# A change to a kernel

A Trainium2 kernel in raw Bass. Each change is traced through the code before it is run; then its result is given, and at the end why.

## The inputs

From the reference program:

~~~python
D_MODEL = 1024
BATCH = 1
SEQ = 256
DEPTH = 2
A_HEADS = 8
A_HEAD_DIM = 64
A_ROT_DIM = A_HEAD_DIM // 4
A_WIDTH = A_HEADS * A_HEAD_DIM
MOBA_BLOCK = 256
MOBA_TOPK = 3
MOBA_Q_CHUNK = 16
B_HEADS = 8
B_NOPE_DIM = 64
B_ROPE_DIM = 32
B_QK_DIM = B_NOPE_DIM + B_ROPE_DIM
B_V_DIM = 64
B_WIDTH = B_HEADS * B_V_DIM
B_Q_RANK = 384
B_KV_RANK = 256
ATTN_Q_BLOCK = 128
ROPE_THETA = 500000.0
N_BRANCH = 2
EPS = 1e-6
NEG = -1e30
D_FF = 2816
N_EXPERTS = 8
EXPERT_TOPK = 2
N_DENSE = (DEPTH + 1) // 2
N_MOE = DEPTH // 2
IN_SPLITS = (A_WIDTH, A_WIDTH, A_WIDTH, B_Q_RANK, B_KV_RANK, B_ROPE_DIM, N_BRANCH * D_MODEL)
IN_WIDTH = sum(IN_SPLITS)
SPLIT_IDX = tuple(int(v) for v in np.cumsum(IN_SPLITS)[:-1])
kernel_name = "hybrid_moba_mla_gated_moe_block"
_drawn_inputs = setup_inputs
def setup_inputs(seed: int = 0) -> dict:
    key = jax.random.key(seed)
    ks = jax.random.split(key, 24)
    f32 = jnp.float32
    def w(k, shape, fan_in):
        return jax.random.normal(k, shape, f32) * (fan_in ** -0.5)
    def g(k, shape):
        return 1.0 + 0.1 * jax.random.normal(k, shape, f32)
    return {
        "x": jax.random.normal(ks[0], (BATCH, SEQ, D_MODEL), f32),
        "attn_norm": g(ks[1], (DEPTH, D_MODEL)),
        "w_in": w(ks[2], (DEPTH, D_MODEL, IN_WIDTH), D_MODEL),
        "moba_q_norm": g(ks[3], (DEPTH, A_HEAD_DIM)),
        "moba_k_norm": g(ks[4], (DEPTH, A_HEAD_DIM)),
        "mla_cq_norm": g(ks[5], (DEPTH, B_Q_RANK)),
        "w_uq": w(ks[6], (DEPTH, B_Q_RANK, B_HEADS * B_QK_DIM), B_Q_RANK),
        "mla_ckv_norm": g(ks[7], (DEPTH, B_KV_RANK)),
        "w_ukv": w(ks[8], (DEPTH, B_KV_RANK, B_HEADS * (B_NOPE_DIM + B_V_DIM)), B_KV_RANK),
        "mla_q_norm": g(ks[9], (DEPTH, B_QK_DIM)),
        "mla_k_norm": g(ks[10], (DEPTH, B_QK_DIM)),
        "w_branch_a": w(ks[11], (DEPTH, A_WIDTH, D_MODEL), A_WIDTH),
        "w_branch_b": w(ks[12], (DEPTH, B_WIDTH, D_MODEL), B_WIDTH),
        "w_out": w(ks[13], (DEPTH, D_MODEL, D_MODEL), D_MODEL),
        "ffn_norm": g(ks[14], (DEPTH, D_MODEL)),
        "dense_w_gate_up": w(ks[15], (N_DENSE, D_MODEL, 2 * D_FF), D_MODEL),
        "dense_w_down": w(ks[16], (N_DENSE, D_FF, D_MODEL), D_FF),
        "router_w": w(ks[17], (N_MOE, D_MODEL, N_EXPERTS), D_MODEL),
        "expert_w_gate_up": w(ks[18], (N_MOE, N_EXPERTS, D_MODEL, 2 * D_FF), D_MODEL),
        "expert_w_down": w(ks[19], (N_MOE, N_EXPERTS, D_FF, D_MODEL), D_FF),
    }
def setup_inputs(seed=0):
    import zlib
    import numpy as np
    out = dict(_drawn_inputs(seed))
    spreads = {}
    factors = {}
    for name, (base, spread) in spreads.items():
        noise = np.random.default_rng([zlib.crc32(name.encode()), seed]).standard_normal(out[name].shape)
        drawn = base * np.exp(spread * noise) if base else spread * noise
        out[name] = __import__('jax').numpy.asarray(drawn.astype(out[name].dtype))
    for name, factor in factors.items():
        out[name] = (out[name] * factor).astype(out[name].dtype)
    return out
~~~

## The kernel

This version passes the check below. Parts that the changes do not touch are left out, as marked.

~~~python
import math
from contextlib import ExitStack
import numpy as np
import concourse.bass as bass
from concourse import mybir
F32 = mybir.dt.float32
F32R = mybir.dt.float32r
I32 = mybir.dt.int32
BF16 = mybir.dt.bfloat16
ALU = mybir.AluOpType
ACT = mybir.ActivationFunctionType
AX_X = mybir.AxisListType.X
P = 128
D = 1024
T = 256
NT = T // P
DT = D // P
# ... lines 18 to 31 left out
NEXP, TOPK = 8, 2
CAP = 96
PASSES = -(-T // CAP)
# ... lines 35 to 46 left out
B_PIECES = {k: slice((0, 4, 6)[k - 2], (4, 6, 8)[k - 2]) if k < 5 else slice(0) for k in range(2, 16)}
STRIPS = 4
STRIP = P // STRIPS
GROUPS = CAP // STRIP
GROUPS_OF = (3, 3, 3, 3, 3, 2, 2, 2)
G_BEFORE = tuple(sum(GROUPS_OF[:i]) for i in range(NEXP + 1))
LATE_LESS = G_BEFORE[NEXP] - GROUPS * NEXP
LEAST = STRIP * min(GROUPS_OF)
SLOT0 = (0, LEAST, T - CAP)
WIDE = [i for i in range(1, NEXP) if GROUPS_OF[i] == GROUPS]
RANK_OF = {i: r for r, i in enumerate(WIDE + [i for i in range(1, NEXP) if i not in WIDE])}
assert GROUPS_OF[0] == GROUPS and LEAST == CAP - STRIP and SLOT0[1] + CAP >= SLOT0[2]
KT_E = D // P
# ... lines 60 to 65 stand in the diff
DN_UNITS = KT_D * STRIPS // E_BLOCKS
PER_ITEM = PIECES * (KT_E + DN_UNITS)
SLOTS = 12
assert KT_D * STRIP == PIECE and E_BLOCKS * DN_UNITS == KT_D * STRIPS
def gu_no(i, c, b):
# ... lines 71 to 75 left out
def packed_experts(gate_up, down):
    e = gate_up.shape[0]
    g = gate_up.reshape(e, STRIPS, KT_E, STRIP, 2, STRIPS, PIECES, PIECE).transpose(0, 6, 2, 1, 3, 5, 4, 7)
    d = down.reshape(e, STRIPS, PIECES, KT_D, STRIP, STRIPS, QUARTER).transpose(0, 2, 3, 5, 1, 4, 6)
    d = d.reshape(e, PIECES, DN_UNITS, E_BLOCKS, P, QUARTER).transpose(0, 1, 2, 4, 3, 5)
    return np.ascontiguousarray(np.concatenate([g.reshape(e, -1, P, E_UNIT), d.reshape(e, -1, P, E_UNIT)], 1))
def ordinary(i):
    return isinstance(i, int) and i < NEXP
def groups_of(i):
    return GROUPS_OF[i] if ordinary(i) else GROUPS
def groups_before(i):
    return G_BEFORE[i] if ordinary(i) else i * GROUPS + LATE_LESS
def y_place(i, g):
    last = groups_of(i) - 1
    return (7, 0) if g == last else (6, g * QUARTER)
def stage_no(i, c, g):
    if ordinary(i):
        return 2 * G_BEFORE[i] + GROUPS_OF[i] * c + g + 1
    return i * (2 * GROUPS) + (2 * LATE_LESS + GROUPS * c + g + 1)
def stage_ahead(i, c, g):
    if c:
        return stage_no(i, 0, g)
    if ordinary(i):
        return stage_no(i - 1, 1, min(g, GROUPS_OF[i - 1] - 1))
    return i * (2 * GROUPS) + 2 * LATE_LESS
# ... lines 101 to 130 left out
def late_no(i, at, more=0):
# ... lines 132 to 161 left out
        both = lambda a, b: np.concatenate([a, b], 1).reshape(NT, P, rot).transpose(1, 0, 2).reshape(P, NT * rot)
# ... lines 163 to 171 left out
        self.bank, self.fill, self.free, self.done = bank, fill, free, done
# ... lines 173 to 175 left out
    def use(self, bank, evacs=1, fills=1):
# ... lines 177 to 183 left out
def trunk(nc, a, out, h_rows):
# ... lines 185 to 200 left out
        for half in range(2):
# ... lines 202 to 216 left out
                tile["gate", l, k // 4, k % 2] = banks.use(4 + k % 2)
# ... lines 218 to 221 left out
        for half in range(2):
# ... lines 223 to 225 left out
        for t, half in MERGES:
# ... lines 227 to 235 left out
        for half in range(2):
# ... lines 237 to 255 left out
    with ExitStack() as ctx:
        def sb(name, shape, dt=F32):
            return ctx.enter_context(nc.sbuf_tensor(name, shape, dt))
        def sem(name):
            return ctx.enter_context(nc.semaphore(name))
# ... lines 261 to 263 left out
        def over(name, shape, at, dt=F32R):
            return nc.alloc_sbuf_tensor_at(name, shape, dt, offset=at)
        ps = [ctx.enter_context(nc.psum_tensor(f"ps{b}", [P, 512], F32)) for b in range(8)]
        x = sb("x_res", [P, NT, D])
        h = sb("h_scaled", [P, NT, D])
        hT_at, hT_hi = placed("hT_hi", [P, DT, T], F32R)
# ... lines 270 to 279 left out
        MIX_COLS = 20224
        mix_at, mix = placed("mix", [P, MIX_COLS])
# ... lines 282 to 305 left out
        def part(n):
            top[0] += n
            return top[0] - n
# ... lines 309 to 311 left out
        gate = mix[:, o_gate:o_gate + 2 * NT * D].rearrange("p (t c) -> p t c", t=NT)
        sq = [mix[:, o_gate + w * NT * HEADS * B_DIM:o_gate + (w + 1) * NT * HEADS * B_DIM] for w in range(2)]
        o_qka = part(2 * NT * WIDTH)
        qk_a = mix[:, o_qka:o_qka + 2 * NT * WIDTH].rearrange("p (w t c) -> p w t c", w=2, t=NT)
        warm = mix[:, o_qka:o_qka + T].bitcast(BF16)
        o_v = part(2 * NT * WIDTH)
        v = mix[:, o_v:o_v + 2 * NT * WIDTH].rearrange("p (b t c) -> p b t c", b=2, t=NT)
        o_qkb = part(2 * NT * HEADS * B_DIM)
        qk_b = mix[:, o_qkb:o_qkb + 2 * NT * HEADS * B_DIM].rearrange("p (w t c) -> p w t c", w=2, t=NT)
        o_ta = part(4 * 4 * P)
        qkT_a = mix[:, o_ta:o_ta + 4 * 4 * P].rearrange("p (g c) -> p g c", g=4)
        prod = mix[:, o_ta:o_ta + 4 * 512].rearrange("p (t b c) -> p t b c", t=NT, b=2)
        o_tb = part(HEADS * 4 * P)
        qkT_b = mix[:, o_tb:o_tb + HEADS * 4 * P].rearrange("p (g c) -> p g c", g=HEADS)
        assert top[0] <= MIX_COLS, top[0]
        lowT = [over(f"lowT_{n}", [P, 5, T], mix_at + 4 * (o_tb + 5 * T * j)) for j, n in enumerate(("hi", "lo"))]
        yT = [over(f"yT_{n}", [P, DT, T], mix_at + 4 * o_) for n, o_ in (("hi", o_qka), ("lo", o_low))]
        merged = [over(f"merged_{n}", [P, DT, T], mix_at + 4 * (o_tb + DT * T * j)) for j, n in enumerate(("hi", "lo"))]
# ... lines 330 to 333 left out
        pT = mix[:, o_low + 2 * NT * WIDTH:o_low + 2 * NT * WIDTH + 2 * 3 * P].rearrange("p (b c) -> p b c", b=2)
        top[0] = 0
        o = part(NT * 512)
        d_act = mix[:, o:o + NT * 512].rearrange("p (t c) -> p t c", t=NT)
        o = part(NT * 512)
        d_hid = mix[:, o:o + NT * 512].rearrange("p (t c) -> p t c", t=NT)
        d_hidT = [[over(f"d_hidT{b}_{n}", [P, 4, T], mix_at + 4 * part(4 * T)) for n in ("hi", "lo")] for b in range(2)]
        top[0] = 0
        hidT_1_at = part(GROUPS * PIECE)
        o = part(NT * CAP)
        sel = mix[:, o:o + NT * CAP].rearrange("p (t c) -> p t c", t=NT)
        o = part(NT * STRIP)
        meta_w = mix[:, o:o + NT * STRIP].rearrange("p (t c) -> p t c", t=NT)
        o = part(CAP)
        meta_T = mix[:, o:o + CAP]
        o = part(6 * (ITEMS + 2))
# ... lines 350 to 357 stand in the diff
        r128 = [mix[:, o + 128 * j:o + 128 * j + 128].rearrange("p (t e j) -> p t e j", t=NT, e=NEXP) for j in range(2)]
        first_hot = mix[:, o:o + NT * CAP].rearrange("p (t c) -> p t c", t=NT)
        o = part(NEXP * 3)
        counts, ranks, window = (mix[:, o + NEXP * j:o + NEXP * (j + 1)] for j in range(3))
        r49 = [mix[:, o_r128 + 64 * j:o_r128 + 64 * j + 49].rearrange("p (e j) -> p e j", e=NEXP - 1) for j in range(2)]
        o = part(16)
# ... lines 364 to 386 stand in the diff
        first_hi_ready = sem("first_hi_ready")
        first_split = sem("first_split")
        used = sem("used")
        filled = [sem(f"bank{b}_filled") for b in range(8)]
# ... lines 391 to 436 left out
        hid_done = sem("hid_done")
# ... lines 438 to 442 left out
        eT_set = sem("eT_set")
        ffn_col_in = sem("ffn_col_in")
        g_row_in = sem("g_row_in")
        router_set = sem("router_set")
# ... lines 447 to 452 stand in the diff
        meta_now = sem("meta_now")
# ... lines 454 to 460 stand in the diff
        items_known = sem("items_known")
        order_known = sem("order_known")
        first_sel = sem("first_sel")
        warm_set = sem("warm_set")
# ... lines 465 to 467 left out
        def view(b, *shape):
            n = math.prod(shape)
            flat = ps[b][:, 0:n]
            return flat if len(shape) == 1 else flat.rearrange("p (a c) -> p a c", a=shape[0])
# ... lines 472 to 489 left out
        def _(sp):
            def rows(ap):
                return ap.rearrange("(k p) c -> p k c", p=P)
            def beside(ap, piece, g):
                (lo, hi), at = BESIDE[piece], FF_AT[FF - 1] + g * DFF
                return rows(ap[lo * P:hi * P, at:at + FF_W[FF - 1]])
# ... lines 496 to 521 left out
            def load_x(t):
                sp.dma_start(x[:, t, :], a["x"][0, t * P:(t + 1) * P, :]).then_inc(x_in[t], 16)
            def load_constants():
                sp.dma_start(cst[:, P:], a["consts"][:, P:]).then_inc(const_in, 16)
                at = 0
                for w, n in (("moba_q_norm", A_DIM), ("moba_k_norm", A_DIM), ("mla_q_norm", B_DIM), ("mla_k_norm", B_DIM)):
                    sp.dma_start(g_heads[:, :, at:at + n], a[w].partition_broadcast(P)).then_inc(heads_in, 16)
                    at += n
                sp.dma_start(ffn_col[:, :], a["ffn_cols"]).then_inc(ffn_col_in, 16)
                sp.dma_start(router[:, :, :], a["router_w"][0].rearrange("(k p) e -> p k e", p=P)).then_inc(router_in, 16)
            sp.dma_start(cst[:, 0:P], a["consts"][:, 0:P]).then_inc(ident_in, 16)
            load_x(0)
            for u, (kind, x0, x1, _) in enumerate(UNITS):
# ... lines 535 to 539 left out
                if u >= RAW:
                    sp.wait_ge(split, u - RAW + 1)
                if kind == "gu" and x0 == FF - 1:
                    for g in range(2):
                        sp.dma_start(one_of_two(raw[r], x1, g), beside(a["dense_w_gate_up"][0], x1, g)).then_inc(raw_in[r], 16)
                else:
                    k, c, src = source(kind, x0, x1)
                    sp.dma_start(raw[r][:, 0:k * c].rearrange("p (k c) -> p k c", k=k), rows(src)).then_inc(raw_in[r], 16)
            def filled_(*key):
                t_ = tile[key]
                sp.wait_ge(filled[t_.bank], t_.fill)
            def first_free(n):
# ... lines 552 to 557 left out
                elif n in (2, 3):
                    sp.wait_ge(split, NU + n - 3)
                elif n == 4:
                    t_ = tile["mT", DEPTH - 1, 1, 1]
                    sp.wait_ge(drained[t_.bank], t_.done)
                    sp.dma_start(g_row, a["ffn_norm"][DEPTH - 1].partition_broadcast(P)).then_inc(g_row_in, 16)
                elif n == 6:
                    sp.wait_ge(used, used_count[U["wo", DEPTH - 1, 1]])
                elif n == 9:
                    filled_("wo", DEPTH - 1, 1, 1)
            def load(n, e, place):
                if n < SLOTS:
                    first_free(n)
                else:
                    sp.wait_ge(e_used, n + 1 - SLOTS)
                sp.dma_start(units[n % SLOTS][:, :], a["experts"][e, place]).then_inc(unit_in[n % SLOTS], 16)
# ... lines 574 to 583 left out
            sp.wait_ge(order_known, 1)
            for i in range(1, NEXP):
                ahead, expert = expert, sp.value_load(order[0:1, RANK_OF[i]:RANK_OF[i] + 1], min_val=1, max_val=NEXP - 1)
# ... lines 587 to 591 left out
            def load_late(i, e):
                for at in range(PER_ITEM):
                    sp.wait_ge(e_used, late_no(i, at, 1 - SLOTS))
                    sp.dma_start(units[at % SLOTS][:, :], a["experts"][e, at]).then_inc(unit_in[at % SLOTS], 16)
            sp.wait_ge(items_known, 1)
            last = sp.value_load(last_item[0:1, 0:1], min_val=NEXP - 1, max_val=ITEMS - 1)
            with sp.If(last > NEXP - 1):
                for k in range(1, PASSES):
# ... lines 600 to 605 stand in the diff
                pe.wait_ge(drained[t.bank], t.free)
            def start(t):
                if t.free:
                    fill(t)
            def evacuated(t):
# ... lines 611 to 613 left out
            def three(out_, left, u, cols, first, final):
                (l_hi, l_lo), q = left, u % SPLIT
                pe.matmul(out_, l_hi, w_hi[q][:, cols], start=first, stop=False, skip_group_check=True)
                pe.matmul(out_, l_hi, w_lo[q][:, cols], start=False, stop=False, skip_group_check=True)
                return pe.matmul(out_, l_lo, w_hi[q][:, cols], start=False, stop=final, skip_group_check=True)
            def three_w(out_, u, cols, right, first, final):
                (r_hi, r_lo), q = right, u % SPLIT
                pe.matmul(out_, w_hi[q][:, cols], r_hi, start=first, stop=False, skip_group_check=True)
                pe.matmul(out_, w_hi[q][:, cols], r_lo, start=False, stop=False, skip_group_check=True)
                return pe.matmul(out_, w_lo[q][:, cols], r_hi, start=False, stop=final, skip_group_check=True)
# ... lines 624 to 639 left out
            def mixer(l):
# ... lines 641 to 717 left out
                def scores(heads):
# ... lines 719 to 724 left out
                    for k in heads:
                        t_ = tile["s", l, k]
                        q, key = q_k(k)
                        pe.matmul(ps[t_.bank][:, P:3 * P], q[:, P:T], key, start=True, stop=True).then_inc(filled[t_.bank], 1)
# ... lines 729 to 737 left out
                    t_ = tile["gate", l, c, t]
# ... lines 739 to 759 left out
                def values(k):
# ... lines 761 to 780 left out
                    for hd in heads:
                        out_, vv = of(hd)
                        last = pe.matmul(out_[:, P:T], vv[:, 1, :], pT[:, hd % 2, 2 * P:3 * P], start=False, stop=True,
                                         skip_group_check=True)
# ... lines 785 to 959 left out
            def routing():
# ... lines 961 to 990 left out
                pe.matmul(bank[:, 8:16], before, chosen[:, 1, :], start=False, stop=True, skip_group_check=True).then_inc(filled[t_.bank], 1)
                for t in range(NT):
                    cols = slice(8 * t, 8 * t + 8)
# ... lines 994 to 998 left out
            def strip(q):
                return slice(STRIP * q, STRIP * (q + 1))
# ... lines 1001 to 1008 left out
            def down_unit(i, c, u, arriving):
                if isinstance(i, int):
# ... lines 1011 to 1018 left out
            def places(no):
                pe.wait_ge(sel_ready, no)
                for t in range(NT):
                    for q in range(STRIPS):
                        last = pe.matmul(ps[7][strip(q), QUARTER:QUARTER + CAP], meta_w[:, t, :], sel[:, t, :],
                                         start=t == 0, stop=t == NT - 1, skip_group_check=True)
                last.then_inc(meta_done, 1)
            def gather_first():
# ... lines 1027 to 1029 left out
                for b in range(KT_E):
                    for t in range(NT):
                        for q in range(STRIPS):
                            at = QUARTER * q + STRIP * b
                            last = pe.matmul(ps[4 + b // 2][strip(q), (b % 2) * CAP:(b % 2 + 1) * CAP], x[:, t, at:at + STRIP],
                                             first_hot[:, t, :], start=t == 0, stop=t == NT - 1, skip_group_check=True)
                    if b % 2:
                        last.then_inc(first_rows, 1)
            def gate_up_e(i, c):
                first = isinstance(i, int) and i + c == 0
                for b in range(KT_E):
                    unit = gate_up_unit(i, c, b)
                    if first and b % 2 == 0:
                        pe.wait_ge((first_act, first_dve)[b // 2 % 2], b // 4 + 1)
                    for g in range(groups_of(i)):
                        if first:
                            if b == 0 and g == 2:
# ... lines 1047 to 1052 stand in the diff
                            for q in range(STRIPS):
                                at = (2 * q + gu) * PIECE
                                last = pe.matmul(ps[2 * g + gu][strip(q), 0:PIECE], eT[:, g, STRIP * b:STRIP * (b + 1)],
                                                 unit[:, at:at + PIECE], start=b == 0, stop=b == KT_E - 1, skip_group_check=True)
                        if b == KT_E - 1 and g < groups_of(i) - 1:
                            last.then_inc(gu_done, 1)
                    last.then_inc(e_used, 1)
                    if c == 1 and b == 1 and isinstance(i, int) and i < NEXP - 1:
                        if i == 0:
                            pe.wait_ge(meta_next, 1)
# ... lines 1063 to 1068 stand in the diff
                bank, at = y_place(i, g)
                last = pe.matmul(ps[bank][strip(s), at:at + QUARTER], hidT[c][:, g, STRIP * k:STRIP * (k + 1)],
                                 unit[:, blk * QUARTER:(blk + 1) * QUARTER], start=c + k + at == 0,
                                 stop=c == 1 and k == KT_D - 1, skip_group_check=True)
                if g == groups_of(i) - 1 and blk == E_BLOCKS - 1:
                    last.then_inc(e_used, 1)
                return last
# ... lines 1076 to 1081 stand in the diff
                        if k == 0 and g == 0 and c == 0:
                            pe.wait_ge(meta_turned, min(i + 2, NEXP) if isinstance(i, int) else i + 1)
                            if isinstance(i, int) and i:
                                pe.wait_ge(y_out, groups_before(i))
                        for s in range(STRIPS):
                            last = down_block(i, c, k, g, s, g == 0)
                        if c == 1 and k == KT_D - 1 and g == n - 2:
                            last.then_inc(y_done, 1)
            def down_last(i, c):
                n = groups_of(i)
                whole = STRIPS * KT_D // E_BLOCKS * E_BLOCKS - E_BLOCKS
                apart = whole // STRIPS
                for k in range(apart):
                    for g in range(n):
                        if k == 0:
                            pe.wait_ge(hidT_set, stage_no(i, c, g))
                        for s in range(STRIPS):
                            down_block(i, c, k, g, s, g == 0)
                for g in range(n):
                    for k in range(apart, KT_D):
                        for s in range(STRIPS):
# ... lines 1103 to 1125 left out
            for i in range(NEXP):
                gate_up_e(i, 0)
                if i:
                    down_e(i - 1, 1)
                else:
                    places(1)
# ... lines 1132 to 1147 stand in the diff
                act.wait_ge(filled[t_.bank], t_.fill)
            act.dma_start(gcol_first, a["attn_norm"].rearrange("l (r c) -> (l r) c", c=P)).then_inc(first_gain_in, 16)
            for name, w, n in (("ffn", "ffn_norm", DT), ("cq", "mla_cq_norm", 3), ("ckv", "mla_ckv_norm", 2)):
                r = DEPTH * G0[name] - FIRST_GAINS
                act.dma_start(gcol_rest[r:r + DEPTH * n, :], a[w].rearrange("l (r c) -> (l r) c", c=P)).then_inc(gain_in, 16)
            act.wait_ge(half_set, 1)
            act.activation(ss_h[:, 0, :], half_neg[:, :], ACT.Square)
            def copy_out(dst, t_, src):
                act.copy(dst, src).then_inc(drained[t_.bank], 1)
            def scaled_out(dst, t_, src, t):
                act.mul(dst, src, rs_x[:, t:t + 1]).then_inc(drained[t_.bank], 1)
            def hi(u):
# ... lines 1160 to 1162 left out
                act.copy(w_hi[u % SPLIT][:, 0:SIZE[u]], raw[u % RAW][:, 0:SIZE[u]]).then_inc(hi_ready, 1)
# ... lines 1164 to 1178 left out
            def low_out(l, t):
                act.wait_ge(norm_rstd, 4 * l + t + 1)
                for name, j, n, at in (("cq", 0, Q_RANK, 0), ("ckv", 1, KV_RANK, Q_RANK)):
# ... lines 1182 to 1184 left out
                    act.activation(mix[:, o_gate + c * Q_RANK:o_gate + c * Q_RANK + n], ps[t_.bank][:, 0:n], ACT.Square,
# ... lines 1186 to 1188 left out
            def mixer(l):
# ... lines 1190 to 1208 left out
                for j, rs in enumerate(((0, 1), (2,), (3, 4))):
                    t_ = tile["lowT", l, j]
                    full(t_)
                    for n, r in enumerate(rs):
                        g = gain(l, "cq", r) if r < 3 else gain(l, "ckv", r - 3)
                        act.mul(lowT[0][:, r, :], ps[t_.bank][:, n * T:(n + 1) * T], g).then_inc(lowT_hi_set, 1)
# ... lines 1215 to 1279 left out
                    t_ = tile["gate", l, c, t]
# ... lines 1281 to 1312 left out
                        t_ = tile["gate", l, c, t]
# ... lines 1314 to 1321 left out
                for n, (t, half) in enumerate(MERGES):
# ... lines 1323 to 1326 left out
                    act.copy(merged[0][:, 4 * half:4 * half + 4, t * P:(t + 1) * P], view(t_.bank, 4, P)).then_inc(merged_hi_set, 1)
# ... lines 1328 to 1333 left out
            def turned_y(l, quad):
# ... lines 1335 to 1337 left out
                act.copy(yT[0][:, 4 * b + 2 * j:4 * b + 2 * j + 2, :], view(t_.bank, 2, T)).then_inc(yT_hi_set, 1)
            def dense():
# ... lines 1340 to 1346 left out
                def turned_high(j):
                    for t in range(NT):
                        act.wait_ge(d_turn, 2 * j + t + 1)
                        act.copy(d_hidT[j % 2][0][:, 0:BLOCKS[j], t * P:(t + 1) * P],
                                 view((4 if j == 0 else 2) + t, BLOCKS[j], P)).then_inc(d_turned_hi, 1)
# ... lines 1352 to 1368 left out
            act.copy(w_hi[0][:, 0:LOW], raw[0][:, 0:LOW]).then_inc(first_hi_ready, 1)
            act.copy(w_hi[0][:, LOW:2 * LOW], raw[0][:, LOW:2 * LOW]).then_inc(hi_ready, 1)
# ... lines 1371 to 1402 left out
            def gathered_first():
                act.wait_ge(ffn_col_in, 16)
                for n, bank in enumerate((4, 6)):
                    act.wait_ge(first_rows, 2 * n + 1)
                    for m in range(2):
                        b = 4 * n + m
                        last = act.mul(eT[:, :, STRIP * b:STRIP * (b + 1)],
                                       ps[bank][:, m * CAP:(m + 1) * CAP].rearrange("p (g c) -> p g c", g=GROUPS), ffn_col[:, b:b + 1])
                    last.then_inc(first_act, 1)
            def silu_e(i, c):
                n = groups_of(i) - 1
                ahead = 2 * (G_BEFORE[i] - i) if ordinary(i) else i * (2 * GROUPS - 2) + 2 * LATE_LESS
                for g in range(groups_of(i)):
                    if g < n:
                        act.wait_ge(gu_done, ahead + (n * c + g + 1))
                    elif isinstance(i, int):
# ... lines 1419 to 1421 left out
                    if not (isinstance(i, int) and i + c == 0):
                        act.wait_ge(hidT_set, stage_ahead(i, c, g))
                    act.activation(e_act[:, g, :], ps[2 * g][:, 0:PIECE], ACT.Silu).then_inc(e_silu, 1)
            def results(i):
                act.wait_ge(meta_now, i + 1)
                n = groups_of(i)
                for g in range(n):
                    if g < n - 1:
                        act.wait_ge(y_done, i + 1)
                    elif isinstance(i, int):
# ... lines 1432 to 1434 left out
                    bank, at = y_place(i, g)
                    act.mul(y_rows[:, g, :], ps[bank][:, at:at + QUARTER], gate_now[:, g:g + 1]).then_inc(y_out, 1)
            gathered_first()
            act.wait_ge(route_ready, 1)
# ... lines 1439 to 1445 stand in the diff
                    results(i - 1)
                else:
                    act.wait_ge(h_out, 16 * NT)
                silu_e(i, 1)
            results(NEXP - 1)
            act.wait_ge(items_known, 1)
            last = act.value_load(last_item[0:1, 0:1], min_val=NEXP - 1, max_val=ITEMS - 1)
            with act.If(last > NEXP - 1):
                with act.Fori(NEXP, ITEMS) as i:
# ... lines 1455 to 1462 stand in the diff
            def step(ins):
                steps[0] += 1
                ins.then_inc(dve_step, 1)
                dve.wait_ge(dve_step, steps[0])
# ... lines 1467 to 1473 left out
            def hT_low(n, t, halves=range(2)):
                for g in halves:
                    t_ = tile["hT", n, t, g]
                    dve.wait_ge(hT_hi_set, 16 * n + 8 * t + 4 * g + 4)
                    for m in range(4):
                        kt = 4 * g + m
                        cols = slice(t * P, (t + 1) * P)
                        dve.scalar_tensor_tensor(
                            out=hT_lo[:, kt, cols], in0=ps[t_.bank][:, m * P:(m + 1) * P], scalar=gain(*NORM_GAIN[n], kt),
                            in1=hT_hi[:, kt, cols].bitcast(F32), op0=ALU.mult, op1=ALU.subtract).then_inc(drained[t_.bank], 1)
            def head_pieces(l, w):
# ... lines 1485 to 1512 left out
                def total():
                    step(dve.tensor_tensor(x12, x12, tmp, ALU.add))
                    dve.sem_inc(qk_normed, 1)
                return [scale] * (w % 2) + [gains] * (w != 2) + [cross, straight, total]
            def mixer(l):
# ... lines 1518 to 1541 left out
                def softmax_max(k):
# ... lines 1543 to 1546 left out
                    ins = dve.tensor_tensor(sc[:, k % 2, :], ps[t_.bank][:, 0:3 * P], con("mask"), ALU.add)
# ... lines 1548 to 1635 left out
                def times_gate(t, half, b):
                    t_ = tile["br", l, half, t, b]
                    full(t_)
                    cols = slice(b * D + half * 512, b * D + (half + 1) * 512)
                    dve.tensor_tensor(prod[:, t, b, :], ps[t_.bank][:, :], gate[:, t, cols], ALU.mult).then_inc(drained[t_.bank], 1)
                def merge(t, half):
# ... lines 1642 to 1647 left out
                    dve.tensor_tensor(prod[:, t, 0, :], prod[:, t, 0, :], prod[:, t, 1, :], ALU.add).then_inc(merged_sum, 1)
                def merged_low(t, half):
# ... lines 1650 to 1652 left out
                    dve.tensor_tensor(parts[1], view(t_.bank, 4, P), parts[0].bitcast(F32), ALU.subtract).then_inc(drained[t_.bank], 1)
# ... lines 1654 to 1665 left out
            def add_to_x(t, *key, halves=range(2)):
                for half in halves:
# ... lines 1668 to 1672 left out
                    xs = x[:, t, half * 512:(half + 1) * 512]
                    dve.tensor_tensor(xs, xs, ps[t_.bank][:, :], ALU.add).then_inc(drained[t_.bank], 1)
            def dense():
# ... lines 1676 to 1682 left out
                def turned_low(j):
                    for t in range(NT):
                        dve.wait_ge(d_turned_hi, 2 * j + t + 1)
                        cols = slice(t * P, (t + 1) * P)
# ... lines 1687 to 1701 left out
            def turned_x(t):
                t_ = tile["xT", t, 1]
                full(t_)
                dve.tensor_copy(xT[:, 4:8, t * P:(t + 1) * P], view(t_.bank, 4, P)).then_inc(drained[t_.bank], 1)
# ... lines 1706 to 1709 left out
            dve.memset(mix[:, o_qka:o_qka + T], 1.0).then_inc(warm_set, 1)
# ... lines 1711 to 1751 left out
                dve.tensor_copy(route[:, 2 + 2 * t, 0:ITEMS + 1], con("token")[:, t:t + 1].broadcast_to([P, ITEMS + 1]))
# ... lines 1753 to 1755 left out
            raw_lg = view(t_.bank, NT, NEXP)
            lower = con("lower8").rearrange("p (e j) -> p e j", e=NEXP).unsqueeze(1).broadcast_to([P, NT, NEXP, NEXP])
            step(dve.tensor_copy(lg, raw_lg))
# ... lines 1759 to 1761 left out
            step(dve.tensor_tensor(r128[1], other, own, ALU.is_equal))
            step(dve.tensor_tensor(r128[1], r128[1], lower, ALU.mult))
            step(dve.tensor_tensor(r128[0], r128[0], r128[1], ALU.add))
            step(dve.reduce_sum(tmp16, r128[0], AX_X))
            dve.tensor_scalar(chosen_b, tmp16, TOPK - 0.5, None, ALU.is_lt).then_inc(sel_bits, 1)
            step(dve.tensor_scalar(chosen, tmp16, TOPK - 0.5, None, ALU.is_lt))
            sign, others = tmp16, less
            dve.tensor_scalar(sign, chosen, 2.0, -1.0, ALU.mult, ALU.add)
            step(dve.tensor_scalar(others, chosen, -1.0, 1.0, ALU.mult, ALU.add))
            r_ = tile["rank"]
            full(r_)
            dve.tensor_tensor(sign, sign, view(r_.bank, NT, NEXP), ALU.mult).then_inc(drained[r_.bank], 1)
            n_ = tile["total"]
            full(n_)
            step(dve.tensor_tensor(others, others, view(n_.bank, NT, NEXP), ALU.mult))
            dve.wait_ge(drained[r_.bank], r_.done)
            step(dve.tensor_tensor(route[:, 0:2, 1:1 + NEXP], sign, others, ALU.add))
            dve.wait_ge(norm_rstd, 8)
            for t in range(NT):
                last = dve.tensor_scalar(first_hot[:, t, :], con("slot_no"), route[:, t, 1:2], rs_x[:, t:t + 1], ALU.is_equal, ALU.mult)
# ... lines 1782 to 1785 left out
            step(dve.reduce_max(r2[0], lg, AX_X))
            dve.tensor_tensor(lg, lg, r2[0].unsqueeze(2).broadcast_to([P, NT, NEXP]), ALU.subtract).then_inc(route_ready, 1)
            dve.wait_ge(drained[n_.bank], n_.done)
            slot_no = con("slot_no")
# ... lines 1790 to 1812 stand in the diff
                for t in range(NT):
                    dve.tensor_scalar(sel[:, t, :], slot_no, stage[:, t:t + 1], None, ALU.is_equal)
                both = stage[:, 2:6].rearrange("p (t m) -> p t m", t=NT).unsqueeze(2).broadcast_to([P, NT, STRIP // 2, 2])
                dve.tensor_copy(meta_w.rearrange("p t (k m) -> p t k m", m=2), both).then_inc(sel_ready, 1)
            def gathered(i):
                dve.wait_ge(e_used, gu_no(i - 1, 1, KT_E - 1) + 1 if isinstance(i, int) else late_no(i, 0))
                dve.wait_ge(rows_in, 16 * (G_BEFORE[i + 1] - GROUPS) if ordinary(i) else i * (16 * GROUPS) + 16 * LATE_LESS)
                for g in range(groups_of(i)):
                    dve.transpose(eT[:, g, :], x_rows[:, g, :]).then_inc(eT_set, 1)
            def gathered_first():
                dve.wait_ge(ffn_col_in, 16)
                for n, bank in enumerate((5, 7)):
                    dve.wait_ge(first_rows, 2 * n + 2)
                    for m in range(2):
                        b = 4 * n + 2 + m
                        last = dve.tensor_scalar(eT[:, :, STRIP * b:STRIP * (b + 1)],
                                                 ps[bank][:, m * CAP:(m + 1) * CAP].rearrange("p (g c) -> p g c", g=GROUPS),
                                                 ffn_col[:, b:b + 1], None, ALU.mult)
                    last.then_inc(first_dve, 1)
            def hidden_e(i, c):
                for g in range(groups_of(i)):
                    n = stage_no(i, c, g)
                    dve.wait_ge(e_silu, n)
                    dve.tensor_tensor(e_act[:, g, :], e_act[:, g, :], ps[2 * g + 1][:, 0:PIECE], ALU.mult).then_inc(hid_done, 1)
                    dve.wait_ge(hid_done, n)
                    dve.transpose(hidT[c][:, g, :], e_act[:, g, :]).then_inc(hidT_set, 1)
            def one_hot_next(i):
                expert = dve.value_load(order[0:1, RANK_OF[i]:RANK_OF[i] + 1], min_val=1, max_val=NEXP - 1)
                one_hot(expert + 1, i + 1)
            def item(i):
                if 0 < i < NEXP - 1:
# ... lines 1844 to 1850 stand in the diff
                    one_hot_next(1)
                if i < NEXP - 1:
                    keep_places(i)
# ... lines 1854 to 1859 stand in the diff
            step(dve.reduce_sum(r2[1], ex, AX_X))
            step(dve.reciprocal(r2[2], r2[1]))
            step(dve.tensor_tensor(ex, ex, r2[2].unsqueeze(2).broadcast_to([P, NT, NEXP]), ALU.mult))
            def gates_of(k):
# ... lines 1864 to 1867 left out
            def slots_of(k):
                at = 1 + k * NEXP
                return dve.scalar_tensor_tensor(out=route[:, 0:2, at:at + NEXP], in0=sign, scalar=float(-SLOT0[k]), in1=others,
                                                op0=ALU.add, op1=ALU.add)
            step(gates_of(0))
# ... lines 1873 to 1880 left out
            step(dve.tensor_tensor(same, other, own, ALU.is_equal))
            step(dve.tensor_tensor(same, same, below, ALU.mult))
            step(dve.tensor_tensor(more, more, same, ALU.add))
            rank = ranks[:, 1:]
            step(dve.reduce_sum(rank, more, AX_X))
            dve.memset(window[:, 0:1], float(STRIP))
            dve.tensor_scalar(window[:, 1:], rank, len(WIDE) - 0.5, float(STRIP), ALU.is_lt, ALU.mult)
            step(dve.tensor_tensor(more, rank.unsqueeze(1).broadcast_to([P, n, n]),
                                   slot_no[:, 0:n].unsqueeze(2).broadcast_to([P, n, n]), ALU.is_equal))
            step(dve.tensor_tensor(more, more, slot_no[:, 1:NEXP].unsqueeze(1).broadcast_to([P, n, n]), ALU.mult))
            step(dve.reduce_sum(rank, more, AX_X))
            dve.tensor_copy(order[0:1, :], rank[0:1, :]).then_inc(order_known, 1)
            step(dve.tensor_scalar(window, window, 0.5, None, ALU.subtract))
            step(dve.tensor_tensor(counts, counts, window, ALU.subtract))
            step(dve.reduce_max(r2[3][:, 0:1], counts, AX_X))
            step(dve.tensor_scalar(r2[4][:, 0:1], r2[3][:, 0:1], float(LEAST + 1), float(ITEMS - NEXP), ALU.is_gt, ALU.mult))
            step(dve.tensor_scalar(r2[5][:, 0:1], r2[4][:, 0:1], float(NEXP - 1), None, ALU.add))
            dve.tensor_copy(last_item[0:1, 0:1], r2[5][0:1, 0:1]).then_inc(items_known, 1)
            slots_of(2)
            gates_of(2)
            at = 1 + NEXP
            step(slots_of(1))
            step(dve.tensor_tensor(chosen, route[:, 0:2, at:at + NEXP], window.unsqueeze(1).broadcast_to([P, NT, NEXP]), ALU.is_gt))
# ... lines 1904 to 1922 stand in the diff
            pool.wait_ge(half_set, 1)
            def rstd(dst, src, parts, ms_sem, n, done, times=1):
                for lo, hi, width in parts:
                    last = pool.tensor_scalar(dst[:, lo:hi], src[:, lo:hi], times / width, times * EPS, ALU.mult, ALU.add)
# ... lines 1927 to 1930 left out
            def norm_rs(n):
                for t in range(NT):
                    pool.wait_ge(norm_sq, 2 * n + t + 1)
                    pool.tensor_scalar(rs_x[:, t:t + 1], ms_x[:, t:t + 1], 1.0, EPS, ALU.mult, ALU.add).then_inc(norm_ms, 1)
# ... lines 1935 to 1975 left out
            def fetch(i):
                pool.wait_ge(meta_next, i + 1)
                if i > 1:
                    pool.wait_ge(eT_set, groups_before(i) - GROUPS)
# ... lines 1980 to 2005 stand in the diff
def build(nc, shapes):
    args = {n: nc.dram_tensor(f"in_{n}_dram", s, F32, kind="ExternalInput").ap() for n, s in shapes.items()}
    out = nc.dram_tensor("out_dram", (1, T, D), F32, kind="ExternalOutput").ap()
    h_rows = nc.dram_tensor("h_rows_dram", (T, D), F32, kind="Internal").ap()
    trunk(nc, args, out, h_rows)
def kernel(**inputs):
# ... lines 2012 to 2017 left out
    arrays["ffn_cols"] = np.ascontiguousarray(
        np.asarray(inputs["ffn_norm"])[DEPTH - 1].reshape(STRIPS, KT_E, STRIP).transpose(0, 2, 1).reshape(P, KT_E))
# ... lines 2020 to 2022 left out
~~~

## The check

Each version is built for the chip and then run in the instruction-level simulator with its race detector on. The run must end, and the outputs must be finite and agree with the reference within bounds. A version can fail by a data race, a semaphore race, a deadlock, NaN or inf, wrong values, a read of memory that it has not written, or a refusal by the build. The simulator fills memory that was never written with NaN and refuses most reads of bytes that still belong to an earlier tile.

## Change 1, to the kernel above

~~~diff
--- before.py
+++ after.py
@@ -60,6 +60,7 @@
 PIECES = 2
 PIECE = DFF // STRIPS // PIECES
 KT_D = PIECE // STRIP
+SPREAD_AT = 4
 QUARTER = D // STRIPS
 E_UNIT = STRIPS * 2 * PIECE
 E_BLOCKS = E_UNIT // QUARTER
@@ -350,8 +351,10 @@
         route = mix[:, o:o + 6 * (ITEMS + 2)].rearrange("p (q i) -> p q i", q=6)
         o = part(6)
         stage = mix[:, o:o + 6]
-        o = part(3 * GROUPS)
-        gate_next, gate_kept, gate_now = (mix[:, o + GROUPS * j:o + GROUPS * (j + 1)] for j in range(3))
+        o = part(5 * GROUPS)
+        gate_next, gate_kept, gate_now, token_next, token_kept = (mix[:, o + GROUPS * j:o + GROUPS * (j + 1)] for j in range(5))
+        o = part(T)
+        token_no = mix[:, o:o + T]
         o = part(16 * 5)
         r16 = [mix[:, o + 16 * j:o + 16 * j + 16].rearrange("p (t e) -> p t e", t=NT) for j in range(5)]
         o = o_r128 = part(2 * 128)
@@ -364,23 +367,22 @@
         r2 = [mix[:, o + 2 * j:o + 2 * j + 2] for j in range(8)]
         ints = -(-(mix_at + 4 * top[0]) // 32) * 32
         last_item = over("last_item", [1, 1], ints, I32)
-        rows_next, rows_kept, rows_now = (over(n, [P, GROUPS], ints + 32 * (j + 1), I32)
-                                          for j, n in enumerate(("rows_next", "rows_kept", "rows_now")))
-        order = over("order", [1, NEXP - 1], ints + 128, I32)
+        rows_next = over("rows_next", [P, GROUPS], ints + 32, I32)
+        order = over("order", [1, NEXP - 1], ints + 64, I32)
         o_units = o_ta - 4 * E_UNIT
-        assert ints + 160 <= mix_at + 4 * o_units
+        assert ints + 96 <= mix_at + 4 * o_units
         g_row = mix[:, o_ta:o_ta + D]
         in_mix = [over(f"m_unit{n}", [P, E_UNIT], mix_at + 4 * (o_units + E_UNIT * n), F32) for n in range(4)]
         in_split = [over(f"s_unit{n}", [P, E_UNIT], e_at + 4 * E_UNIT * n, F32) for n in range(8)]
         units = [in_mix[3], in_mix[2], in_split[0], in_split[1], in_mix[1], in_mix[0]] + in_split[2:]
         xT = over("xT", [P, DT, T], hT_at, F32)
         e_act = over("e_act", [P, GROUPS, PIECE], hT_at, F32)
+        spread = over("spread", [P, GROUPS, T], hT_at + 4 * GROUPS * PIECE, F32)
         eT = over("eT", [P, GROUPS, D // STRIPS], hT_at + 4 * DT * T, F32)
         hidT = [over("hidT_0", [P, GROUPS, PIECE], hT_at + 4 * (DT * T + GROUPS * D // STRIPS), F32),
                 over("hidT_1", [P, GROUPS, PIECE], mix_at + 4 * hidT_1_at, F32)]
         x_rows, y_rows = (h[:, t, 0:GROUPS * QUARTER].rearrange("p (g c) -> p g c", g=GROUPS) for t in range(NT))
         h_quarters = h_rows.rearrange("t (r c) -> (t r) c", r=STRIPS)
-        out_quarters = out[0].rearrange("t (r c) -> (t r) c", r=STRIPS)
         raw_in = [sem(f"raw{r}_in") for r in range(RAW)]
         hi_ready = sem("hi_ready")
         split = sem("split")
@@ -447,6 +449,8 @@
         h_gained = sem("h_gained")
         h_out = sem("h_out")
         x_out = sem("x_out")
+        spread_set = sem("spread_set")
+        spread_done = sem("spread_done")
         meta_done = sem("meta_done")
         meta_turned = sem("meta_turned")
         meta_next = sem("meta_next")
@@ -454,7 +458,6 @@
         rows_in = sem("rows_in")
         y_out = sem("y_out")
         rows_added = sem("rows_added")
-        rows_landed = sem("rows_landed")
         route_exp = sem("route_exp")
         sel_bits = sem("sel_bits")
         route_ready = sem("route_ready")
@@ -600,6 +603,11 @@
                     load_late(k * NEXP, 0)
                     with sp.Fori(1, NEXP) as e:
                         load_late(e + k * NEXP, e)
+            for half in range(2):
+                cols = slice(half * 512, (half + 1) * 512)
+                sp.wait_ge(rows_added, last * 2 + (half + 1))
+                sp.dma_start(out[0, :, cols].rearrange("(t p) c -> p t c", p=P), x[:, :, cols]).then_inc(x_out, 16)
+            sp.wait_ge(x_out, 16 * 2)
         @block.tensor
         def _(pe):
             def fill(t):
@@ -1047,6 +1055,9 @@
                                 pe.wait_ge(first_dve, 1)
                         elif b == 0:
                             pe.wait_ge(hid_done, stage_ahead(i, c, g))
+                            if c == 0 and g == 0 and ordinary(i):
+                                if i > 1:
+                                    pe.wait_ge(rows_added, 2 * (i - 1))
                             if c == 0:
                                 pe.wait_ge(eT_set, groups_before(i) + (g + 1 - GROUPS))
                         for gu in range(2):
@@ -1063,6 +1074,18 @@
                         else:
                             pe.wait_ge(y_out, groups_before(i))
                         places(i + 2)
+            def spread_group(i, g):
+                for t in range(NT):
+                    for s in range(STRIPS):
+                        last = pe.matmul(ps[s][:, t * QUARTER:(t + 1) * QUARTER], spread[strip(s), g, t * P:(t + 1) * P],
+                                         y_rows[strip(s), g, :], start=g + t == 0, stop=g == groups_of(i) - 1, skip_group_check=True)
+                return last
+            def spread_rows(i):
+                pe.wait_ge(spread_set, i + 1)
+                for g in range(groups_of(i)):
+                    pe.wait_ge(y_out, groups_before(i) + (g + 1))
+                    last = spread_group(i, g)
+                last.then_inc(spread_done, 1)
             def down_block(i, c, k, g, s, arriving):
                 u, blk = divmod(STRIPS * k + s, E_BLOCKS)
                 unit = down_unit(i, c, u, arriving and blk == 0)
@@ -1076,6 +1099,9 @@
             def down_e(i, c):
                 n = groups_of(i)
                 for k in range(KT_D):
+                    if k == SPREAD_AT and c == 0 and ordinary(i) and i:
+                        pe.wait_ge(hid_done, stage_no(i, 1, n - 1))
+                        spread_rows(i - 1)
                     for g in range(n):
                         if k == 0:
                             pe.wait_ge(hidT_set, stage_no(i, c, g))
@@ -1132,16 +1158,19 @@
                 gate_up_e(i, 1)
                 down_e(i, 0)
             down_last(NEXP - 1, 1)
+            spread_rows(NEXP - 1)
             pe.wait_ge(items_known, 1)
             last = pe.value_load(last_item[0:1, 0:1], min_val=NEXP - 1, max_val=ITEMS - 1)
             with pe.If(last > NEXP - 1):
                 with pe.Fori(NEXP, ITEMS) as i:
                     pe.wait_ge(y_out, groups_before(i))
+                    pe.wait_ge(rows_added, i * 2)
                     places(i + 1)
                     for c in range(PIECES):
                         gate_up_e(i, c)
                     for c in range(PIECES):
                         down_e(i, c)
+                    spread_rows(i)
         @block.scalar
         def _(act):
             def full(t_):
@@ -1439,7 +1468,6 @@
             act.activation(r16[4], r16[0], ACT.Exp).then_inc(route_exp, 1)
             act.activation(ss_h[:, 0, :], r16[0].rearrange("p t e -> p (t e)"), ACT.Silu)
             keep_rows(1)
-            act.dma_start(out[0].rearrange("(t p) c -> p t c", p=P), x[:, :, :]).then_inc(x_out, 16)
             for i in range(NEXP):
                 silu_e(i, 0)
                 if i:
@@ -1455,8 +1483,6 @@
                     for c in range(PIECES):
                         silu_e(i, c)
                     results(i)
-            act.wait_ge(rows_added, last * (16 * GROUPS) + 16 * (GROUPS + LATE_LESS))
-            act.copy(r2[0], r2[1])
         @block.vector
         def _(dve):
             steps = [0]
@@ -1790,23 +1816,33 @@
             def stage_item(staged_, column, n_staged):
                 dve.tensor_copy(staged_, route[:, :, bass.ds(column, 1)].rearrange("p q i -> p (q i)")).then_inc(staged, 1)
                 dve.wait_ge(staged, n_staged)
-            def places_now(i, rows, gate):
-                dve.wait_ge(rows_landed, i + 1)
+            def places_now(i, token, gate):
                 dve.wait_ge(meta_next, i + 1)
-                dve.tensor_copy(rows_now[:, :], rows[:, :])
                 dve.tensor_copy(gate_now, gate).then_inc(meta_now, 1)
+                for g in range(groups_of(i)):
+                    last = dve.tensor_scalar(spread[:, g, :], token_no, token[:, g:g + 1], None, ALU.is_equal)
+                last.then_inc(spread_set, 1)
             def keep_places(i):
                 dve.wait_ge(meta_next, i + 1)
                 if i:
                     dve.wait_ge(meta_now, i)
-                dve.tensor_copy(rows_kept[:, :], rows_next[:, :])
+                    dve.wait_ge(spread_set, i)
+                dve.tensor_copy(token_kept, token_next)
                 dve.tensor_copy(gate_kept, gate_next)
+            def add_rows(i):
+                dve.wait_ge(spread_done, i + 1)
+                for half in range(2):
+                    for q in (2 * half, 2 * half + 1):
+                        xs = x[:, :, q * QUARTER:(q + 1) * QUARTER]
+                        last = dve.tensor_tensor(xs, xs, view(q, NT, QUARTER), ALU.add)
+                    last.then_inc(rows_added, 1)
             def places_next(i):
                 dve.wait_ge(meta_done, i + 1)
                 dve.transpose(meta_T, ps[7][:, QUARTER:QUARTER + CAP]).then_inc(meta_turned, 1)
                 dve.wait_ge(meta_turned, i + 1)
                 by_group = meta_T.rearrange("p (g i) -> p g i", g=GROUPS)
                 dve.tensor_scalar(rows_next[:, :], by_group[:, :, 0], float(STRIPS), con("strip_no"), ALU.mult, ALU.add)
+                dve.tensor_copy(token_next, by_group[:, :, 0])
                 dve.tensor_copy(gate_next, by_group[:, :, 1]).then_inc(meta_next, 1)
             def one_hot(column, n_staged):
                 stage_item(stage, column, n_staged)
@@ -1844,7 +1880,7 @@
                     one_hot_next(i + 1)
                 hidden_e(i, 0)
                 if i:
-                    places_now(i - 1, rows_kept, gate_kept)
+                    places_now(i - 1, token_kept, gate_kept)
                 else:
                     places_next(0)
                     dve.wait_ge(order_known, 1)
@@ -1854,6 +1890,8 @@
                     places_next(i + 1)
                     gathered(i + 1)
                 hidden_e(i, 1)
+                if i:
+                    add_rows(i - 1)
             gathered_first()
             dve.wait_ge(route_exp, 1)
             step(dve.tensor_tensor(ex, ex, chosen, ALU.mult))
@@ -1904,19 +1942,25 @@
             for t in range(NT):
                 last = dve.tensor_tensor(route[:, 3 + 2 * t, at:at + NEXP], chosen[:, t, :], ex[:, t, :], ALU.mult)
             step(last)
+            for n, w in ((0, CAP), (CAP, CAP), (2 * CAP, T - 2 * CAP)):
+                last = dve.tensor_scalar(token_no[:, n:n + w], slot_no[:, 0:w], float(n), None, ALU.add)
+            step(last)
             for i in range(NEXP):
                 item(i)
-            places_now(NEXP - 1, rows_next, gate_next)
+            places_now(NEXP - 1, token_next, gate_next)
+            add_rows(NEXP - 1)
             last = dve.value_load(last_item[0:1, 0:1], min_val=NEXP - 1, max_val=ITEMS - 1)
             with dve.If(last > NEXP - 1):
                 with dve.Fori(NEXP, ITEMS) as i:
                     one_hot(i + 1, i + 1)
                     dve.wait_ge(meta_now, i)
+                    dve.wait_ge(spread_set, i)
                     places_next(i)
                     gathered(i)
-                    places_now(i, rows_next, gate_next)
+                    places_now(i, token_next, gate_next)
                     for c in range(PIECES):
                         hidden_e(i, c)
+                    add_rows(i)
         @block.gpsimd
         def _(pool):
             pool.memset(half_neg[:, :], -0.5).then_inc(half_set, 1)
@@ -1980,26 +2024,14 @@
                 for g in range(groups_of(i)):
                     pool.indirect_dma_start(x_rows[:, g, :], None, h_quarters,
                                             bass.IndirectOffsetOnAxis(rows_next[:, g:g + 1], 0)).then_inc(rows_in, 16)
-            def add_rows(i):
-                if i:
-                    pool.wait_ge(rows_added, 16 * groups_before(i))
-                pool.sem_inc(rows_landed, 1)
-                for g in range(groups_of(i)):
-                    pool.wait_ge(y_out, groups_before(i) + g + 1)
-                    pool.indirect_dma_start(out_quarters, bass.IndirectOffsetOnAxis(rows_now[:, g:g + 1], 0), y_rows[:, g, :], None,
-                                            compute_op=ALU.add).then_inc(rows_added, 16)
             pool.wait_ge(h_out, 16 * NT)
-            pool.wait_ge(x_out, 16)
             for i in range(1, NEXP):
                 fetch(i)
-                add_rows(i - 1)
-            add_rows(NEXP - 1)
             pool.wait_ge(items_known, 1)
             last = pool.value_load(last_item[0:1, 0:1], min_val=NEXP - 1, max_val=ITEMS - 1)
             with pool.If(last > NEXP - 1):
                 for i in range(NEXP, ITEMS):
                     fetch(i)
-                    add_rows(i)
 _INS = ["x", "attn_norm", "w_in", "moba_q_norm", "moba_k_norm", "mla_cq_norm", "w_uq", "mla_ckv_norm", "w_ukv",
         "mla_q_norm", "mla_k_norm", "w_branch_a", "w_branch_b", "w_out", "ffn_norm", "dense_w_gate_up",
         "dense_w_down", "router_w"]
~~~

### Trace

1. Hunks in order.
- `SPREAD_AT = 4`.
- `part(5 * GROUPS)` adds `token_next`, `token_kept`; `part(T)` adds `token_no`.
- `rows_kept`, `rows_now` go; `order` moves to `ints + 64`.
- `spread` [128, 3, 256] at `hT_at + 4 * GROUPS * PIECE`; `out_quarters` goes.
- Semaphores: `spread_set`, `spread_done` added, `rows_landed` removed.
- SP stores `x` to `out` in two halves behind `rows_added`.
- PE: `gate_up_e` waits on `rows_added`; `spread_rows` writes ps0..ps3; it is called in `down_e` at k = 4, after `down_last` and in the late loop.
- ACT loses the early `x` store and its final wait.
- DVE: `places_now` builds `spread`, `add_rows` adds ps0..ps3 into `x`, `token_no` is built.
- Pool loses `add_rows` and the `x_out` wait.

2. Space. PIECE = 2816/4/2 = 352 and KT_D = 11, so k = 4 occurs. `e_act` takes floats 0..1056 from `hT_at`, `spread` 1056..1824, `eT` starts at 2048: no overlap. The low part of `mix` grows by 6 + 256 floats. The `o_units` assertion cannot be summed, since `part` calls are left out. The older names over these bytes, `hT_hi` and `xT`, are last read in lines left out.

3. Program order per item i. PE: `gate_up_e(i, 0)`, `down_e(i - 1, 1)`, `gate_up_e(i, 1)`, `down_e(i, 0)` holding `spread_rows(i - 1)`. ACT: `silu_e(i, 0)`, `results(i - 1)`, `silu_e(i, 1)`. DVE: `hidden_e(i, 0)`, `places_now(i - 1)`, `keep_places(i)`, `places_next(i + 1)`, `gathered(i + 1)`, `hidden_e(i, 1)`, `add_rows(i - 1)`.

4. Do banks 0..3 pass safely between users? `spread_rows(i - 1)` follows `pe.wait_ge(hid_done, stage_no(i, 1, n - 1))`, the last multiply of `hidden_e(i, 1)`; each multiply waited `e_silu`, so ACT's and DVE's reads of the gate/up banks are complete. For i = 1 the value is 6 + 3 + 2 + 1 = 12, the twelfth multiply. `add_rows(i - 1)` waits `spread_done >= i`. `gate_up_e(i, 0)` waits `rows_added >= 2 * (i - 1)`: for i = 2 that is 2, given by `add_rows(0)`; for i = 7 it is 12, given by `add_rows(5)`. All agree.

5. The tail is different. `down_last(7, 1)` is followed by `spread_rows(7)`, which writes ps0..ps3 with `start=True`. The previous contents come from `spread_rows(6)` inside `down_e(7, 0)` and are read by `add_rows(6)`. No `gate_up_e` stands between the two, so no `rows_added` wait on PE. Does another wait carry the order? `spread_rows(7)` waits `spread_set >= 8`, raised in `places_now(7)`, which DVE issues after `item(7)` ends with `add_rows(6)`. The increment sits on a later DVE instruction's completion, and the Trainium skill, "PSUM — Partial Sum Buffer", states that the VectorE queue is strict FIFO; the earlier adds have read their banks by then. `down_last` waits `hidT_set` from before `add_rows(6)`, so this `spread_set` wait alone closes it.

6. Accumulation flags. `start=g + t == 0` starts each bank ps[s] once, over all 128 partitions. The same page states that a start clears the written-bits of the whole bank on the quadrants written, so (g = 0, t = 1) overwrites columns 256..511 and g = 1, 2 accumulate. Operands `spread[strip(s), ...]` and `y_rows[strip(s), ...]` both start at partition 32s. The four row tiles go to four different banks, which avoids the row-tile collision. `view(q, NT, QUARTER)` maps column t·256 + c to `x[:, t, q·256 + c]`; one PSUM input per add is legal.

7. `spread` overwrite. `places_now(i)` rewrites `spread` in `item(i + 1)`, after `add_rows(i - 1)` waited `spread_done >= i`, so PE's read in `spread_rows(i - 1)` is complete. For i = 7 the wait in `add_rows(6)` serves.

8. `y_rows` overwrite, formerly held through `rows_landed` and `meta_now`. `results(i)` waits `meta_now >= i + 1`, raised in `places_now(i)`, which DVE issues after its wait `spread_done >= i`. So `spread_rows(i - 1)` has finished reading `y_rows`. In the late loop `add_rows(i - 1)` precedes `places_now(i)` likewise.

9. Same-engine hazards on DVE; the Trainium skill, "VectorE: DVE Perf Modes", warns that a same-engine read after write needs a semaphore.
- `token_no`: closed by `step(last)`; the widths 96, 96, 64 cover 256 columns.
- `token_next`: written before the `meta_next` increment; `keep_places(i)` and `places_now(7)` wait `meta_next >= i + 1`.
- `token_next` rewritten in `places_next(i + 1)` after the copy in `keep_places(i)`: the wait on `meta_turned` follows a later DVE transpose.
- `token_kept`: written in `keep_places(i)`, read in `places_now(i)` after the `hid_done` waits of `hidden_e`. Its rewrite waits `spread_set >= i`.
- `x` written by `add_rows(i - 1)`, read by `add_rows(i)`. For ordinary items `hidden_e` waits intervene. At the tail `add_rows(7)` waits `spread_done >= 8`, which descends from `spread_set >= 8`, a DVE completion later than `add_rows(6)`.

10. Other readers of `x`. `gather_first` on PE precedes `spread_done`. The expert-stage `h` production precedes `h_out`, which Pool waits before `fetch(1)`, and `gathered(1)` precedes `add_rows(0)`. The first write to `x` is therefore behind them.

11. Empty slots. Where `sel` has no match, `places` gives token 0 and gate 0, so `spread` selects token 0 with a zero row of `y_rows`; the sum is unchanged. With two groups only g = 0, 1 of `spread` and `y_rows` are written and read.

12. Semaphore counts. `rows_added` reaches 2 per item, 16 after item 7; SP waits `last * 2 + 1` = 15 and 16 for last = 7, each raised right after the half it stores. Increments come from one engine. `x_out` is waited only at 32, after both DMAs. The late loop wait `rows_added >= i * 2` matches items 0..i−1.

13. Is there a cycle? In `item(i)` DVE needs `places(i + 2)` and `e_used` from `gate_up_e(i, 1)`, both before `spread_rows(i - 1)` on PE. PE's `spread_rows(i - 1)` needs `hid_done`, `spread_set >= i` and `y_out` of `results(i - 1)`, all issued earlier without dependence on `down_e(i, 0)`. `add_rows(i - 1)` then follows. At the tail `places_now(7)` needs only `spread_rows(6)`; `results(7)` follows `down_last`. No cycle forms.

14. Removed blocks. With Pool's `add_rows` gone, `fetch(i)` keeps `meta_next` and `eT_set` waits, and `rows_next` is rewritten only after `gathered(i)` waited `rows_in`. DVE's late `value_load` of `last_item` comes after many stepped instructions.

15. Weighing. No fault appears in the printed lines. The riskiest new access is `spread_rows(NEXP - 1)` writing ps0..ps3 after `add_rows(6)` read them, closed by `pe.wait_ge(spread_set, i + 1)`. The residual doubt lies in the unsummed space assertion and the omitted lines. The version is expected to pass.

Verdict before the run: it passes the check (chance of passing: 72 in 100).

### Result

The version passed the check. It also gave the right result on a Trainium2 chip.

## Why change 1 passed

A near version failed with a data race:

~~~text
PsumBankConflict: PSUM bank conflict (core 0): PE WRITE(ps6) and the earlier PE WRITE(ps6) both use PSUM bank 6, partitions 0-31, and nothing orders them: the earlier instruction is PE instruction #3737 and engine PE is only synchronized with PE instructions through #3688. PSUM collision: two Tensor Engine matmuls from different row tiles (stationary operands at SBUF partitions 0 and 32, tiling mode 32x128) write the same PSUM bank quadrant (partitions 0-127 and 0-127) without ordering. The PE array runs different row tiles of one tiling mode concurrently; on trn2 this is NRT error 1004 (PSUM_COLLISION) at 4 or more fp32 columns per matmul and silently wrong sums at 1-2 columns.
[cut]
~~~

From that version to this one (the hunks that bear on the fault; 7 others are left out):

~~~diff
--- before.py
+++ after.py
@@ -1054,4 +1056,7 @@
                         elif b == 0:
                             pe.wait_ge(hid_done, stage_ahead(i, c, g))
+                            if c == 0 and g == 0 and ordinary(i):
+                                if i > 1:
+                                    pe.wait_ge(rows_added, 2 * (i - 1))
                             if c == 0:
                                 pe.wait_ge(eT_set, groups_before(i) + (g + 1 - GROUPS))
@@ -1070,30 +1075,16 @@
                             pe.wait_ge(y_out, groups_before(i))
                         places(i + 2)
-                    if c == 1 and b in (3, 5) and ordinary(i) and i:
-                        if b == 3:
-                            pe.wait_ge(meta_turned, min(i + 2, NEXP))
-                        spread_rows(i - 1, (b - 3) // 2)
-            def spread_block(i, t, g, base):
-                for s in range(STRIPS):
-                    bank, at = base + s // 2, s % 2 * QUARTER
-                    last = pe.matmul(ps[bank][:, at:at + QUARTER], spread[strip(s), g, t * P:(t + 1) * P], y_rows[strip(s), g, :],
-                                     start=g + at == 0, stop=g == groups_of(i) - 1, skip_group_check=True)
+            def spread_group(i, g):
+                for t in range(NT):
+                    for s in range(STRIPS):
+                        last = pe.matmul(ps[s][:, t * QUARTER:(t + 1) * QUARTER], spread[strip(s), g, t * P:(t + 1) * P],
+                                         y_rows[strip(s), g, :], start=g + t == 0, stop=g == groups_of(i) - 1, skip_group_check=True)
                 return last
-            def spread_rows(i, t):
-                pe.wait_ge(y_out, groups_before(i) + groups_of(i))
-                pe.wait_ge(spread_set, i + 1)
-                if not ordinary(i) or t:
-                    pe.wait_ge(rows_added, i * NT + t)
-                for g in range(groups_of(i)):
-                    last = spread_block(i, t, g, 6)
-                last.then_inc(spread_done, 1)
-            def spread_last(i):
+            def spread_rows(i):
                 pe.wait_ge(spread_set, i + 1)
                 for g in range(groups_of(i)):
-                    pe.wait_ge(y_out, groups_before(i) + g + 1)
-                    for t in range(NT):
-                        last = spread_block(i, t, g, 2 * t)
-                        if g == groups_of(i) - 1:
-                            last.then_inc(spread_done, 1)
+                    pe.wait_ge(y_out, groups_before(i) + (g + 1))
+                    last = spread_group(i, g)
+                last.then_inc(spread_done, 1)
             def down_block(i, c, k, g, s, arriving):
                 u, blk = divmod(STRIPS * k + s, E_BLOCKS)
@@ -1109,4 +1100,7 @@
                 n = groups_of(i)
                 for k in range(KT_D):
+                    if k == SPREAD_AT and c == 0 and ordinary(i) and i:
+                        pe.wait_ge(hid_done, stage_no(i, 1, n - 1))
+                        spread_rows(i - 1)
                     for g in range(n):
                         if k == 0:
@@ -1836,10 +1830,10 @@
                 dve.tensor_copy(token_kept, token_next)
                 dve.tensor_copy(gate_kept, gate_next)
-            def add_rows(i, base=(6, 6)):
-                for t in range(NT):
-                    dve.wait_ge(spread_done, i * NT + (t + 1))
-                    for half in range(2):
-                        xs = x[:, t, half * 512:(half + 1) * 512]
-                        last = dve.tensor_tensor(xs, xs, ps[base[t] + half][:, :], ALU.add)
+            def add_rows(i):
+                dve.wait_ge(spread_done, i + 1)
+                for half in range(2):
+                    for q in (2 * half, 2 * half + 1):
+                        xs = x[:, :, q * QUARTER:(q + 1) * QUARTER]
+                        last = dve.tensor_tensor(xs, xs, view(q, NT, QUARTER), ALU.add)
                     last.then_inc(rows_added, 1)
             def places_next(i):
~~~

The most fragile place is the new `spread_group`. Its stationary operand `spread[strip(s), g, ...]` starts at partition 32·s, so the four values of `s` are four row tiles, and each writes all 128 output partitions. The Trainium skill, "PSUM — Partial Sum Buffer", states that different row tiles must not write one bank at the same time and that software has to keep them apart. The message states the same rule. The line that holds it is the destination `ps[s][:, t * QUARTER:(t + 1) * QUARTER]`: each row tile has its own bank, and the token half `t` selects the columns.

The near version used the same operands with `bank, at = base + s // 2, s % 2 * QUARTER`. With base 6, `s = 0` and `s = 1` both wrote ps6 back to back with no wait; disjoint columns do not help. That fits the message (ps6, operands at partitions 0 and 32), so #3737 is likely the `s = 0` matmul of a `spread_block`. Its effect on a chip: not run.

The four banks are shared with gate/up. `pe.wait_ge(hid_done, stage_no(i, 1, n - 1))` holds the spread until gate/up's readers finish, and `pe.wait_ge(rows_added, 2 * (i - 1))` holds the next gate/up until `add_rows` has read them.

The trace in hindsight. The forecast was right. Step 6 decided it ("four different banks"), though step 15 ranked the tail as riskiest.

Step 5, "this `spread_set` wait alone closes it", is false: `spread_rows(7)` also waits `y_out >= 20` (19 + 1), raised by `results(7)` behind `meta_now >= 8`, which `places_now(7)` raises after `add_rows(6)`.

Step 9, "Its rewrite waits `spread_set >= i`", is off by one: the rewrite after `places_now(i)` is `keep_places(i + 1)`, which waits for `i + 1`.

Steps 2, 10 and 11 rested on left-out lines: the last readers of `hT_hi` and `xT`, the production of `h`, and the contents of `route`. The result settles those doubts and the `o_units` assertion.

To carry over. When a change adds matmuls whose stationary operands start at different 32-partition strips and whose outputs cover the same partitions, write out the bank index per strip. Within one tiling mode, each strip needs its own bank, or a wait or an explicit drain between them, since different columns of one bank still collide.
